# Phase-1 unit rework: paired interleaved products, in-place low-half splits, and new buffer counts for the shared pools

A Trainium2 kernel in Tile, reviewed for correctness before it was run.

## The reference

~~~python
import jax, jax.numpy as jnp
from jax import lax
import numpy as np
D_MODEL = 2048
BATCH = 1
SEQ = 1024
DEPTH = 1
CHUNK = 64
EPS = 1e-6
D_A = D_MODEL // 2
A_HEADS = 8
A_DK = D_A // A_HEADS
A_DV = D_A // A_HEADS
D_B = D_MODEL // 2
CONV_W = 3
N_BRANCH = 2
IN_SIZES = (D_A, D_A, D_A, D_A, D_B, D_B, D_B, D_B)
IN_COLS = sum(IN_SIZES)
kernel_name = "hgrn2_shortconv_gated_hybrid"
def rms_norm(x, gain):
    xf = x.astype(jnp.float32)
    y = xf * lax.rsqrt(jnp.mean(xf * xf, axis=-1, keepdims=True) + EPS)
    return (y * gain.astype(jnp.float32)).astype(x.dtype)
def hgrn2_chunkwise(q, log_f, k, v):
    bsz, s, h, dk = q.shape
    dv = v.shape[-1]
    n = s // CHUNK
    q, log_f, k = (t.reshape(bsz, n, CHUNK, h, dk) for t in (q, log_f, k))
    v = v.reshape(bsz, n, CHUNK, h, dv)
    b = jnp.cumsum(log_f, axis=2)
    b_mid = b[:, :, CHUNK // 2 - 1:CHUNK // 2]
    b_last = b[:, :, CHUNK - 1:]
    q_rel = q * jnp.exp(b - b_mid)
    k_rel = k * jnp.exp(b_mid - b)
    scores = jnp.einsum('bnthd,bnshd->bnhts', q_rel, k_rel)
    causal = jnp.tril(jnp.ones((CHUNK, CHUNK), dtype=bool))
    scores = jnp.where(causal, scores, 0.0)
    o_intra = jnp.einsum('bnhts,bnshv->bnthv', scores, v)
    d_state = jnp.einsum('bnshd,bnshv->bnhdv', k * jnp.exp(b_last - b), v)
    decay = jnp.exp(b_last[:, :, 0])
    def step(state, inp):
        ds_c, dec_c = inp
        return dec_c[..., None] * state + ds_c, state
    state0 = jnp.zeros((bsz, h, dk, dv), jnp.float32)
    _, state_before = lax.scan(step, state0, (jnp.moveaxis(d_state, 1, 0), jnp.moveaxis(decay, 1, 0)))
    state_before = jnp.moveaxis(state_before, 0, 1)
    o_inter = jnp.einsum('bnthd,bnhdv->bnthv', q * jnp.exp(b), state_before)
    return (o_intra + o_inter).reshape(bsz, s, h, dv)
def causal_depthwise_conv(u, w, bias):
    s = u.shape[1]
    up = jnp.pad(u, ((0, 0), (CONV_W - 1, 0), (0, 0)))
    y = bias
    for j in range(CONV_W):
        y = y + w[j] * up[:, j:j + s]
    return y
def setup_inputs(seed: int = 0) -> dict:
    key = jax.random.key(seed)
    ks = jax.random.split(key, 16)
    f32 = jnp.float32
    nrm = lambda k, shape, scale: (jax.random.normal(k, shape, f32) * scale)
    return {
        "x": nrm(ks[0], (BATCH, SEQ, D_MODEL), 1.0),
        "c": nrm(ks[1], (BATCH, D_MODEL), 1.0),
        "w_ada": nrm(ks[2], (DEPTH, D_MODEL, 3 * D_MODEL), D_MODEL ** -0.5),
        "b_ada": nrm(ks[3], (DEPTH, 3 * D_MODEL), 0.02),
        "g_pre": 1.0 + nrm(ks[4], (DEPTH, D_MODEL), 0.02),
        "w_in": nrm(ks[5], (DEPTH, D_MODEL, IN_COLS), D_MODEL ** -0.5),
        "lb_logits": nrm(ks[6], (DEPTH + 1, D_A), 0.1),
        "g_head_a": 1.0 + nrm(ks[7], (DEPTH, A_DV), 0.02),
        "conv_w": nrm(ks[8], (DEPTH, CONV_W, D_B), CONV_W ** -0.5),
        "conv_b": nrm(ks[9], (DEPTH, D_B), 0.02),
        "w_up_a": nrm(ks[10], (DEPTH, D_A, D_MODEL), D_A ** -0.5),
        "w_up_b": nrm(ks[11], (DEPTH, D_B, D_MODEL), D_B ** -0.5),
        "w_merge": nrm(ks[12], (DEPTH, D_MODEL, N_BRANCH * D_MODEL), D_MODEL ** -0.5),
        "b_merge": nrm(ks[13], (DEPTH, N_BRANCH * D_MODEL), 0.02),
        "w_o": nrm(ks[14], (DEPTH, D_MODEL, D_MODEL), D_MODEL ** -0.5),
        "g_post": 1.0 + nrm(ks[15], (DEPTH, D_MODEL), 0.02),
    }
def reference(x, c, w_ada, b_ada, g_pre, w_in, lb_logits, g_head_a, conv_w, conv_b,
              w_up_a, w_up_b, w_merge, b_merge, w_o, g_post):
    bsz, s, _ = x.shape
    split_at = [int(v) for v in np.cumsum(IN_SIZES)[:-1]]
    lb_all = jnp.cumsum(jax.nn.softmax(lb_logits.astype(jnp.float32), axis=0), axis=0)
    c_act = jax.nn.silu(c)
    for l in range(DEPTH):
        mod = jnp.einsum('bd,de->be', c_act, w_ada[l]) + b_ada[l]
        shift, scale, gate = (m[:, None, :] for m in jnp.split(mod, 3, axis=-1))
        h = rms_norm(x, g_pre[l]) * (1.0 + scale) + shift
        proj = jnp.einsum('bsd,de->bse', h, w_in[l])
        q_a, f_a, i_a, z_a, gate_bb, gate_cc, v_b, z_b = jnp.split(proj, split_at, axis=-1)
        lb = lb_all[l]
        f = lb + (1.0 - lb) * jax.nn.sigmoid(f_a.astype(jnp.float32))
        log_f = jnp.log(f)
        k_a = 1.0 - f
        heads = lambda t: t.reshape(bsz, s, A_HEADS, -1)
        o_a = hgrn2_chunkwise(heads(q_a.astype(jnp.float32)), heads(log_f), heads(k_a),
                              heads(i_a.astype(jnp.float32)))
        o_a = rms_norm(o_a, g_head_a[l]).reshape(bsz, s, D_A).astype(x.dtype)
        y_a = o_a * jax.nn.silu(z_a)
        conv_out = causal_depthwise_conv(gate_cc * v_b, conv_w[l], conv_b[l])
        y_b = gate_bb * conv_out * jax.nn.silu(z_b)
        p_a = jnp.einsum('bse,ed->bsd', y_a, w_up_a[l])
        p_b = jnp.einsum('bse,ed->bsd', y_b, w_up_b[l])
        merge = jax.nn.sigmoid(jnp.einsum('bsd,de->bse', h, w_merge[l]) + b_merge[l])
        m_a, m_b = jnp.split(merge, N_BRANCH, axis=-1)
        out = jnp.einsum('bsd,de->bse', m_a * p_a + m_b * p_b, w_o[l])
        x = x + gate * rms_norm(out, g_post[l])
    return x
_drawn_inputs = setup_inputs
def setup_inputs(seed=0):
    import zlib
    import numpy as np
    out = dict(_drawn_inputs(seed))
    spreads = {}
    factors = {'g_pre': 3.018,
     'lb_logits': 3.998,
     'g_head_a': 64.0,
     'conv_b': 37.842,
     'b_merge': 8.0,
     'g_post': 14.766}
    for name, (base, spread) in spreads.items():
        noise = np.random.default_rng([zlib.crc32(name.encode()), seed]).standard_normal(out[name].shape)
        drawn = base * np.exp(spread * noise) if base else spread * noise
        out[name] = __import__('jax').numpy.asarray(drawn.astype(out[name].dtype))
    for name, factor in factors.items():
        out[name] = (out[name] * factor).astype(out[name].dtype)
    return out
~~~

## The kernel before

This version passed the check below.

~~~python
from contextlib import ExitStack
import concourse.bass as bass
import concourse.tile as tile
from concourse import mybir
from concourse.masks import make_identity
from concourse._compat import with_exitstack
F32 = mybir.dt.float32
F32R = mybir.dt.float32r
U8 = mybir.dt.uint8
AF = mybir.ActivationFunctionType
ALU = mybir.AluOpType
AX = mybir.AxisListType
P = 128
S = 1024
D = 2048
KT = D // P
HS = 512
NH = 8
CH = 64
EPS = 1e-6
@with_exitstack
def tile_hgrn2_shortconv_block(
    ctx: ExitStack,
    tc: tile.TileContext,
    x, c, w_ada, b_ada, g_pre, w_in, lb_logits, g_head_a, conv_w, conv_b,
    w_up_a, w_up_b, w_merge, b_merge, w_o, g_post, out,
):
    nc = tc.nc
    mult, add, sub = ALU.mult, ALU.add, ALU.subtract
    x = x[0]
    out = out[0]
    w_ada_v = w_ada[0].rearrange("(k p) (t e) -> p k t e", p=P, t=3)
    halves_v = lambda w: w[0].rearrange("(g two p) e -> p two g e", p=P, two=2)
    w_in_v, w_merge_v = halves_v(w_in), halves_v(w_merge)
    w_up_a_v, w_up_b_v = halves_v(w_up_a), halves_v(w_up_b)
    w_o_v = w_o[0].rearrange("(g two p) (q c e) -> p two g q c e", p=P, two=2, q=2, c=2)
    const = ctx.enter_context(tc.tile_pool(name="const", bufs=1))
    wp = ctx.enter_context(tc.tile_pool(name="wp", bufs=2))
    big = ctx.enter_context(tc.tile_pool(name="big", bufs=38, side="right"))
    dram = ctx.enter_context(tc.tile_pool(name="dram", bufs=1, space=bass.MemoryType.DRAM))
    psum = ctx.enter_context(tc.tile_pool(name="psum", bufs=4, space=bass.MemoryType.PSUM))
    NU = 48
    u_scr = [dram.tile([P, 3, HS], F32, name=f"u_scr{i}") for i in range(NU)]
    s_scr = [dram.tile([P, 2, S], F32, name=f"s_scr{i}") for i in range(NU)]
    hb_scr = [[dram.tile([P, S], F32, name=f"hb_scr{p}_{g}") for g in range(8)] for p in range(3)]
    y_scr = [dram.tile([P, S], F32, name=f"y_scr{i}") for i in range(16)]
    g_scr = [dram.tile([P, S], F32, name=f"g_scr{i}") for i in range(32)]
    pb_scr = [dram.tile([P, S], F32, name=f"pb_scr{i}") for i in range(16)]
    m_scr = [dram.tile([P, S], F32, name=f"m_scr{i}") for i in range(16)]
    t2_scr = [dram.tile([P, S], F32, name=f"t2_scr{i}") for i in range(8)]
    gg_scr = dram.tile([P, D], F32, name="gg_scr")
    def ps(tag, name):
        return psum.tile([P, HS], F32, tag=tag, name=name)
    def bigt(dt, name):
        return big.tile([P, S], dt, tag="big", name=name)
    def pair(name):
        return big.tile([P, 2, HS], F32R, tag="big", name=name)
    ident = const.tile([P, P], F32, name="ident")
    make_identity(nc, ident)
    rows_c = const.tile([16, P], F32, name="rows_c")
    nc.scalar.dma_start(out=rows_c, in_=c[0].rearrange("(n p) -> n p", p=P))
    rows_a = const.tile([80, P], F32, name="rows_a")
    rows_b = const.tile([49, P], F32, name="rows_b")
    b_rows = b_ada[0].rearrange("(n p) -> n p", p=P)
    nc.gpsimd.dma_start(out=rows_a[0:16], in_=g_pre[0].rearrange("(n p) -> n p", p=P))
    nc.gpsimd.dma_start(out=rows_a[16:48], in_=b_rows[0:32])
    nc.gpsimd.dma_start(out=rows_a[48:80], in_=b_merge[0].rearrange("(n p) -> n p", p=P))
    nc.gpsimd.dma_start(out=rows_b[0:24], in_=conv_w[0].rearrange("j (n p) -> (j n) p", p=P))
    nc.gpsimd.dma_start(out=rows_b[24:32], in_=conv_b[0].rearrange("(n p) -> n p", p=P))
    nc.gpsimd.dma_start(out=rows_b[32:48], in_=lb_logits.rearrange("r (n p) -> (r n) p", p=P))
    nc.gpsimd.dma_start(out=rows_b[48:49], in_=g_head_a)
    eps_t = const.tile([P, 1], F32, name="eps_t")
    nc.vector.memset(eps_t, EPS)
    ones = const.tile([P, P], F32, name="ones")
    nc.vector.memset(ones, 1.0)
    pc = ps("aux", "pc")
    nc.tensor.transpose(out=pc[:, 0:16], in_=rows_c, identity=ident[0:16, 0:16])
    c_act = const.tile([P, 16], F32, name="c_act")
    nc.scalar.activation(out=c_act, in_=pc[:, 0:16], func=AF.Exp, scale=-1.0)
    nc.vector.tensor_scalar(out=c_act, in0=c_act, scalar1=1.0, scalar2=None, op0=add)
    nc.vector.reciprocal(out=c_act, in_=c_act)
    nc.vector.tensor_mul(out=c_act, in0=pc[:, 0:16], in1=c_act)
    cols = const.tile([P, 80 + 49], F32, name="cols")
    nc.tensor.transpose(out=pc[:, 16:96], in_=rows_a, identity=ident[0:80, 0:80])
    nc.tensor.transpose(out=pc[:, 96:145], in_=rows_b, identity=ident[0:49, 0:49])
    nc.vector.tensor_copy(out=cols, in_=pc[:, 16:145])
    gpre_c = cols[:, 0:16]
    bshift_c = cols[:, 16:32]
    bscale_c = cols[:, 32:48]
    bm_c = cols[:, 48:80]
    cw_c = cols[:, 80:104]
    cb_c = cols[:, 104:112]
    gh_c = cols[:, 128:129]
    ones_r = const.tile([P, P], F32R, name="ones_r")
    nc.vector.tensor_copy(out=ones_r, in_=ones)
    ss = const.tile([P, 8, 2], F32, name="ss")
    rr = const.tile([P, 8], F32, name="rr")
    lo_h, hi_h = slice(0, HS), slice(HS, S)
    halves = [lo_h, hi_h]
    def mm3(o, ah, al, bh, bl, first, last):
        nc.tensor.matmul(o, ah, bh, start=first, stop=False, skip_group_check=True)
        nc.tensor.matmul(o, ah, bl, start=False, stop=False, skip_group_check=True)
        nc.tensor.matmul(o, al, bh, start=False, stop=last, skip_group_check=True)
    def split_w(raw, shape=(8, P), out_t=None):
        if out_t is None:
            out_t = [wp.tile([P, *shape], F32R, tag=t, name=t) for t in ("w_hi", "w_lo")]
        hi, lo = out_t
        nc.scalar.copy(out=hi, in_=raw)
        nc.vector.tensor_sub(out=lo, in0=raw, in1=hi.bitcast(F32))
        return hi, lo
    def split_h(t, raw, eng):
        eng(out=t[:, 0], in_=raw)
        nc.vector.tensor_sub(out=t[:, 1], in0=raw, in1=t[:, 0].bitcast(F32))
    STAGES = ("p1", "p6", "p2", "p7", "p5", "p4", "p3")
    def factor(stage, he, ho, tmp):
        b11, b12, b21, b22 = he[:, lo_h], he[:, hi_h], ho[:, lo_h], ho[:, hi_h]
        v = nc.vector
        if stage == "p1":
            return b11
        if stage == "p6":
            v.tensor_sub(out=b11, in0=b12, in1=b11)
            t = tmp()
            v.tensor_sub(out=t, in0=b22, in1=b11)
            v.tensor_sub(out=b12, in0=b22, in1=b12)
            return t
        if stage == "p2":
            return b21
        if stage == "p7":
            return b12
        if stage == "p5":
            return b11
        if stage == "p4":
            t = tmp()
            v.tensor_sub(out=t, in0=b22, in1=b11)
            v.tensor_sub(out=b21, in0=t, in1=b21)
            return b21
        return b22
    def product(o, w, f, more=False):
        n = len(f)
        for g in range(n):
            mm3(o, w[0][:, g], w[1][:, g], f[g][:, 0], f[g][:, 1], g == 0 and not more, g == n - 1)
    ph_pool = tc.tile_pool(name="ph0", bufs=2)
    ph = ph_pool.__enter__()
    xrow = [[None] * 2 for _ in range(8)]
    xT = [None] * KT
    def load_x(si):
        for q in range(2):
            t = bigt(F32, f"x_{si}_{q}")
            nc.sync.dma_start(out=t, in_=x[si * P:(si + 1) * P, q * S:(q + 1) * S])
            xrow[si][q] = t
    def norm_x(si):
        for q in range(2):
            xq = xrow[si][q]
            junk = wp.tile([P, S], F32, tag="raw", name="junk", bufs=5)
            if q:
                nc.scalar.activation(out=junk, in_=xq, func=AF.Square, accum_out=ss[:, si, q:q + 1])
            else:
                nc.vector.scalar_tensor_tensor(out=junk, in0=xq, scalar=1.0, in1=xq, op0=mult, op1=mult, accum_out=ss[:, si, q:q + 1])
        rs = rr[:, si:si + 1]
        nc.vector.tensor_add(out=rs, in0=ss[:, si, 0:1], in1=ss[:, si, 1:2])
        nc.scalar.activation(out=rs, in_=rs, func=AF.Sqrt, scale=1.0 / D, bias=eps_t)
        nc.vector.reciprocal(out=rs, in_=rs)
        if si % 2:
            nc.vector.tensor_scalar(out=xrow[si][1], in0=xrow[si][1], scalar1=rs, scalar2=None, op0=mult)
        else:
            nc.scalar.activation(out=xrow[si][1], in_=xrow[si][1], func=AF.Copy, scale=rs)
        nc.gpsimd.tensor_scalar(out=xrow[si][0], in0=xrow[si][0], scalar1=rs, scalar2=0.0, op0=mult, op1=add)
    def transpose_x(hf):
        for k in range(KT):
            p = ps("mm", "px")
            for st in range(4):
                nc.tensor.transpose(out=p[:, st * P:(st + 1) * P],
                                    in_=xrow[hf * 4 + st][k // 8][:, (k % 8) * P:(k % 8 + 1) * P], identity=ident)
            if hf == 0:
                xT[k] = bigt(F32, f"xT_{k}")
            if k % 2:
                nc.vector.tensor_copy(out=xT[k][:, halves[hf]], in_=p)
            else:
                nc.scalar.copy(out=xT[k][:, halves[hf]], in_=p)
    a_c = const.tile([P, 16], F32, name="a_c")
    sh_c = const.tile([P, 16], F32, name="sh_c")
    blocks = [(t, q) for q in range(4) for t in (1, 0)]
    on_vector = (1, 4)
    def ada_block(n):
        t, q = blocks[n]
        on_v = n in on_vector
        row = ph.tile([P, HS], F32, tag="row", name="row")
        if not on_v:
            prow = ps("aux", "prow")
        for k in range(0, KT, 2):
            raw = ph.tile([P, 2, HS], F32, tag="ada", name="ada_raw", bufs=4)
            nc.sync.dma_start(out=raw, in_=w_ada_v[:, k:k + 2, t, q * HS:(q + 1) * HS])
            for j in (k, k + 1):
                sc = c_act[:, j:j + 1]
                if not on_v:
                    nc.tensor.matmul(prow[0:1, :], sc, raw[:, j - k, :], start=(j == 0), stop=(j == KT - 1))
                elif j == 0:
                    nc.vector.tensor_scalar(out=row, in0=raw[:, 0, :], scalar1=sc, scalar2=None, op0=mult)
                else:
                    nc.vector.scalar_tensor_tensor(out=row, in0=raw[:, j - k, :], scalar=sc, in1=row, op0=mult, op1=add)
        if not on_v:
            nc.vector.tensor_copy(out=row[0:1, :], in_=prow[0:1, :])
        pa = ps("aux", "pa")
        for b in range(4):
            bs = slice(b * P, (b + 1) * P)
            n_p = P if on_v else 1
            nc.tensor.matmul(pa[:, b:b + 1], row[0:n_p, bs], ones[0:n_p, 0:1], start=(b == 0), stop=(b == 3), skip_group_check=True)
        k4 = slice(4 * q, 4 * q + 4)
        if t == 1:
            nc.vector.tensor_add(out=a_c[:, k4], in0=pa[:, 0:4], in1=bscale_c[:, k4])
            nc.vector.scalar_tensor_tensor(out=a_c[:, k4], in0=a_c[:, k4], scalar=1.0, in1=gpre_c[:, k4], op0=add, op1=mult)
        else:
            nc.vector.tensor_add(out=sh_c[:, k4], in0=pa[:, 0:4], in1=bshift_c[:, k4])
    fa = {s: [None] * 8 for s in STAGES}
    def factors_h(g):
        for k in (2 * g, 2 * g + 1):
            nc.scalar.activation(out=xT[k], in_=xT[k], func=AF.Identity, scale=a_c[:, k:k + 1], bias=sh_c[:, k:k + 1])
        tmp = lambda: ph.tile([P, HS], F32, tag="t", name="t2")
        for s in STAGES:
            raw = factor(s, xT[2 * g], xT[2 * g + 1], tmp)
            t = pair(f"f{s}_{g}")
            if s in ("p5", "p4", "p3"):
                split_h(t, raw, nc.gpsimd.tensor_copy)
                nc.gpsimd.dma_start(out=hb_scr[("p5", "p4", "p3").index(s)][g], in_=t.rearrange("p a b -> p (a b)").bitcast(F32))
            else:
                split_h(t, raw, nc.scalar.copy)
                fa[s][g] = t
    for si in range(8):
        load_x(si)
    for si in range(4):
        norm_x(si)
    transpose_x(0)
    ada_block(0)
    for si in range(4, 8):
        norm_x(si)
    transpose_x(1)
    ada_block(1)
    for q in range(4):
        if q:
            ada_block(2 * q)
            ada_block(2 * q + 1)
        factors_h(2 * q)
        factors_h(2 * q + 1)
    ph_pool.__exit__(None, None, None)
    ph_pool = tc.tile_pool(name="ph1", bufs=1, reuse_waits="tile")
    ph = ph_pool.__enter__()
    units = [(w_in_v, (2 * j) * 1024 + i * P, (2 * j + 1) * 1024 + i * P) for i in range(NH) for j in range(4)]
    units += [(w_merge_v, 256 * m, 256 * m + P) for m in range(16)]
    def load_q(view, par, e0):
        raw = wp.tile([P, 8, P], F32, tag="raw", name="w_raw", bufs=5)
        nc.sync.dma_start(out=raw, in_=view[:, par, :, e0:e0 + P])
        return raw
    def unit_a(u):
        view, e1, e2 = units[u]
        a11, a21 = load_q(view, 0, e1), load_q(view, 0, e2)
        a22, a12 = load_q(view, 1, e2), load_q(view, 1, e1)
        o = ph.tile([P, 3, HS], F32, tag="o", name="o", bufs=2)
        s1, s2, s4 = (ph.tile([P, 8, P], F32, tag=f"s{n}", name=f"s{n}") for n in (1, 2, 4))
        px, py = ps("mm", "px"), ps("mm", "py")
        product(px, split_w(a11), fa["p1"])
        nc.vector.tensor_add(out=s1, in0=a21, in1=a22)
        nc.vector.tensor_sub(out=s2, in0=s1, in1=a11)
        nc.gpsimd.dma_start(out=s_scr[u][:, 0], in_=s1.rearrange("p a b -> p (a b)"))
        nc.scalar.copy(out=o[:, 2], in_=px)
        product(py, split_w(s2), fa["p6"])
        nc.vector.tensor_add(out=o[:, 1], in0=o[:, 2], in1=py)
        nc.vector.tensor_sub(out=s4, in0=a12, in1=s2)
        nc.gpsimd.dma_start(out=s_scr[u][:, 1], in_=s4.rearrange("p a b -> p (a b)"))
        product(px, split_w(a12), fa["p2"], more=True)
        nc.scalar.copy(out=o[:, 0], in_=px)
        nc.vector.tensor_sub(out=a21, in0=a11, in1=a21)
        product(py, split_w(a21), fa["p7"], more=True)
        nc.vector.tensor_add(out=o[:, 2], in0=o[:, 2], in1=py)
        nc.gpsimd.dma_start(out=u_scr[u], in_=o)
    gacc = [None]
    def gate_step(n):
        eb, kq = n // 8, n % 8
        raw = bigt(F32, "ga_raw").rearrange("p (k e) -> p k e", k=2)
        nc.sync.dma_start(out=raw, in_=w_ada_v[:, 2 * kq:2 * kq + 2, 2, eb * HS:(eb + 1) * HS])
        if kq == 0:
            gacc[0] = bigt(F32, "gacc")
        acc = gacc[0][:, lo_h]
        for j in range(2):
            k = 2 * kq + j
            if k == 0:
                nc.vector.tensor_scalar(out=acc, in0=raw[:, 0, :], scalar1=c_act[:, 0:1], scalar2=None, op0=mult)
            else:
                nc.vector.scalar_tensor_tensor(out=acc, in0=raw[:, j, :], scalar=c_act[:, k:k + 1], in1=acc, op0=mult, op1=add)
        if kq == 7:
            pg = ps("aux", "pg")
            nc.tensor.matmul(pg, ones, acc, start=True, stop=True)
            bg = bigt(F32, "bg")
            e0 = eb * HS
            nc.gpsimd.dma_start(out=bg[:, lo_h], in_=b_ada[:, 2 * D + e0:2 * D + e0 + HS].to_broadcast([P, HS]))
            nc.gpsimd.dma_start(out=bg[:, hi_h], in_=g_post[:, e0:e0 + HS].to_broadcast([P, HS]))
            gg = gacc[0][:, hi_h]
            nc.vector.tensor_add(out=gg, in0=pg, in1=bg[:, lo_h])
            nc.vector.tensor_mul(out=gg, in0=gg, in1=bg[:, hi_h])
            nc.gpsimd.dma_start(out=gg_scr[:, e0:e0 + HS], in_=gg)
    for u in range(NU):
        unit_a(u)
        if u >= 4 and u < 36:
            gate_step(u - 4)
    ph_pool.__exit__(None, None, None)
    ph_pool = tc.tile_pool(name="ph2", bufs=1, reuse_waits="tile")
    ph = ph_pool.__enter__()
    fb = {s: [None] * 8 for s in ("p5", "p4", "p3")}
    for n, s in enumerate(("p5", "p4", "p3")):
        for g in range(8):
            fb[s][g] = pair(f"f{s}_{g}")
            nc.gpsimd.dma_start(out=fb[s][g].rearrange("p a b -> p (a b)").bitcast(F32), in_=hb_scr[n][g])
    d_ring = []
    d_n = [0]
    def d_tile():
        if len(d_ring) < 6:
            d_ring.append(bigt(F32, f"d{len(d_ring)}"))
        t = d_ring[d_n[0] % 6]
        d_n[0] += 1
        return t
    def unit_b(u):
        view, e1, e2 = units[u]
        s1, s4 = (wp.tile([P, 8, P], F32, tag="raw", name="s_raw", bufs=5) for _ in range(2))
        nc.sync.dma_start(out=s1.rearrange("p a b -> p (a b)"), in_=s_scr[u][:, 0])
        a22 = load_q(view, 1, e2)
        d1, d2 = d_tile(), d_tile()
        nc.sync.dma_start(out=d2[:, lo_h], in_=u_scr[u][:, 2])
        nc.sync.dma_start(out=s4.rearrange("p a b -> p (a b)"), in_=s_scr[u][:, 1])
        nc.sync.dma_start(out=d1.rearrange("p (a b) -> p a b", a=2), in_=u_scr[u][:, 0:2])
        pz, pw = ps("mm", "pz"), ps("mm", "pw")
        product(pz, split_w(s1), fb["p5"])
        nc.vector.tensor_add(out=d2[:, hi_h], in0=d2[:, lo_h], in1=pz)
        product(pw, split_w(a22), fb["p4"])
        nc.vector.tensor_sub(out=d2[:, lo_h], in0=d2[:, lo_h], in1=pw)
        product(pz, split_w(s4), fb["p3"], more=True)
        nc.vector.tensor_add(out=d1[:, hi_h], in0=d1[:, hi_h], in1=pz)
        return d1, d2
    scan_m = ph.tile([P, HS], F32, name="scan_m")
    nc.vector.memset(scan_m, 1.0)
    nc.vector.memset(scan_m.rearrange("p (c t) -> p c t", t=CH)[:, :, 0:1], 0.0)
    cmask_f = ph.tile([P, P], F32, name="cmask_f")
    nc.gpsimd.memset(cmask_f, 1.0)
    nc.gpsimd.affine_select(
        out=cmask_f, in_=cmask_f, pattern=[[1, P]], compare_op=ALU.is_ge,
        fill=0.0, base=0, channel_multiplier=-1,
    )
    cmask = ph.tile([P, 4, P], U8, name="cmask")
    for j in range(4):
        nc.vector.tensor_copy(out=cmask[:, j, :], in_=cmask_f)
    sc_buf = [ph.tile([P, 4, P], F32, name=f"sc_buf{i}") for i in range(2)]
    for t in sc_buf:
        nc.gpsimd.memset(t, 0.0)
    lbt = const.tile([P, 6, 8], F32, name="lbt")
    noml = const.tile([P, 8], F32, name="noml")
    lb_c, oml_c = lbt[:, 4, :], lbt[:, 5, :]
    l0, l1 = cols[:, 112:120], cols[:, 120:128]
    nc.vector.tensor_max(lbt[:, 0, :], l0, l1)
    nc.vector.tensor_sub(lbt[:, 1, :], l0, lbt[:, 0, :])
    nc.vector.tensor_sub(lbt[:, 2, :], l1, lbt[:, 0, :])
    nc.scalar.activation(out=lbt[:, 1:3, :], in_=lbt[:, 1:3, :], func=AF.Exp)
    nc.vector.tensor_add(lbt[:, 3, :], lbt[:, 1, :], lbt[:, 2, :])
    nc.vector.reciprocal(out=lbt[:, 3, :], in_=lbt[:, 3, :])
    nc.vector.tensor_mul(lbt[:, 4, :], lbt[:, 1, :], lbt[:, 3, :])
    nc.vector.tensor_scalar(out=lbt[:, 5, :], in0=lbt[:, 4, :], scalar1=-1.0, scalar2=1.0, op0=mult, op1=add)
    nc.vector.tensor_scalar(out=noml, in0=lbt[:, 5, :], scalar1=-1.0, scalar2=None, op0=mult)
    slots = {}
    def wide(tag):
        if tag not in slots:
            slots[tag] = bigt(F32, tag)
        return slots[tag]
    def small(name, dt=F32):
        return ph.tile([P, HS], dt, tag="m", name=name, bufs=5)
    class Head:
        def __init__(self, hd):
            self.hd = hd
        def f(self, sig):
            hd = self.hd
            nc.scalar.activation(out=sig, in_=sig, func=AF.Sigmoid)
            lf, b, e1, e2, e3 = wide("lf"), wide("b"), wide("e1"), wide("e2"), wide("e3")
            dec = ph.tile([P, S // CH, 1], F32, tag="dec", name="dec")
            nc.scalar.activation(out=lf, in_=sig, func=AF.Ln, scale=oml_c[:, hd:hd + 1], bias=lb_c[:, hd:hd + 1])
            nc.vector.tensor_scalar(out=sig, in0=sig, scalar1=noml[:, hd:hd + 1], scalar2=oml_c[:, hd:hd + 1], op0=mult, op1=add)
            for hs in halves:
                nc.vector.tensor_tensor_scan(out=b[:, hs], data0=scan_m, data1=lf[:, hs], initial=0.0, op0=mult, op1=add)
            b3, e23, e33 = (t.rearrange("p (c t) -> p c t", t=CH) for t in (b, e2, e3))
            nch = S // CH
            nc.vector.tensor_sub(out=e33, in0=b3[:, :, CH - 1:CH].to_broadcast([P, nch, CH]), in1=b3)
            nc.vector.tensor_sub(out=e23, in0=b3, in1=b3[:, :, CH // 2 - 1:CH // 2].to_broadcast([P, nch, CH]))
            nc.scalar.activation(out=e3, in_=e3, func=AF.Exp)
            nc.scalar.activation(out=e1, in_=e2, func=AF.Exp)
            nc.scalar.activation(out=e2, in_=e2, func=AF.Exp, scale=-1.0)
            nc.scalar.activation(out=b, in_=b, func=AF.Exp)
            nc.vector.tensor_mul(out=e3, in0=e3, in1=sig)
            nc.vector.tensor_mul(out=e2, in0=e2, in1=sig)
            nc.gpsimd.tensor_copy(out=dec, in_=b3[:, :, CH - 1:CH])
            d2 = dec.rearrange("p (b two) x -> p b two x", two=2)
            decp = ph.tile([P, S // P, 1], F32, tag="decp", name="decp")
            nc.gpsimd.tensor_mul(out=decp, in0=d2[:, :, 0], in1=d2[:, :, 1])
            self.e1, self.e2, self.e3, self.eb, self.dec, self.decp = e1, e2, e3, b, d2, decp
        def q(self, src):
            for t in (self.e1, self.eb):
                nc.vector.tensor_mul(out=t, in0=t, in1=src)
        def flip(self, dst, src):
            for hf in range(2):
                p = ps("aux", "pk")
                for j in range(4):
                    nc.tensor.transpose(out=p[:, j * P:(j + 1) * P], in_=src[:, hf * HS + j * P:hf * HS + (j + 1) * P], identity=ident)
                nc.scalar.copy(out=dst[:, halves[hf]], in_=p)
        def k_nat(self):
            self.flip(self.e3, self.e3)
        def v(self, src):
            self.vn = wide("vn")
            self.flip(self.vn, src)
        def z(self, src):
            self.zs = wide("zs")
            nc.scalar.activation(out=self.zs, in_=src, func=AF.Sigmoid)
            nc.vector.tensor_mul(out=self.zs, in0=self.zs, in1=src)
        def scores(self):
            px = [ps("aux", "sc0"), ps("aux", "sc1")]
            for blk in range(8):
                hf, c0 = blk // 4, (blk % 4) * P
                t0, t1 = slice(blk * P, blk * P + CH), slice(blk * P + CH, blk * P + P)
                lo, up = px[hf][0:CH], px[1 - hf][CH:P]
                first, last = blk % 4 == 0, blk % 4 == 3
                nc.tensor.matmul(lo[:, c0:c0 + CH], self.e2[:, t0], self.e1[:, t0], start=first, stop=False, skip_group_check=True)
                nc.tensor.matmul(up[:, c0 + CH:c0 + P], self.e2[:, t1], self.e1[:, t1], start=first, stop=last, skip_group_check=True)
                nc.tensor.matmul(lo[:, c0 + CH:c0 + P], self.e3[:, t0], self.eb[:, t1], start=False, stop=last, skip_group_check=True)
            for hf in range(2):
                nc.vector.copy_predicated(out=sc_buf[hf][0:CH].rearrange("p a b -> p (a b)"),
                                          mask=cmask[0:CH].rearrange("p a b -> p (a b)"), data=px[hf][0:CH])
                nc.vector.copy_predicated(out=sc_buf[hf][CH:P, :, CH:P], mask=cmask[CH:P, :, CH:P],
                                          data=px[1 - hf][CH:P].rearrange("p (a b) -> p a b", b=P)[:, :, CH:P])
            k4, q4 = (t.rearrange("p (b two t) -> p b two t", two=2, t=CH) for t in (self.e3, self.eb))
            nc.vector.tensor_mul(out=k4[:, :, 0], in0=k4[:, :, 0], in1=self.dec[:, :, 1].to_broadcast([P, 8, CH]))
            nc.vector.tensor_mul(out=q4[:, :, 1], in0=q4[:, :, 1], in1=self.dec[:, :, 0].to_broadcast([P, 8, CH]))
        def states(self):
            st = ph.tile([P, 7, P], F32, tag="st", name="st")
            pd = [ps("aux", "pd0"), ps("aux", "pd1")]
            for b in range(7):
                bs = slice(b * P, (b + 1) * P)
                nc.tensor.matmul(pd[b // 4][:, (b % 4) * P:(b % 4 + 1) * P], self.e3[:, bs], self.vn[:, bs],
                                 start=(b % 4 == 0), stop=(b in (3, 6)), skip_group_check=True)
            for b in range(7):
                dsc = pd[b // 4][:, (b % 4) * P:(b % 4 + 1) * P]
                if b == 0:
                    nc.vector.tensor_copy(out=st[:, 0, :], in_=dsc)
                else:
                    nc.vector.scalar_tensor_tensor(out=st[:, b, :], in0=st[:, b - 1, :], scalar=self.decp[:, b, :], in1=dsc, op0=mult, op1=add)
            self.st = st
        def o(self):
            self.po = [ps("aux", "po0"), ps("aux", "po1")]
            self.sq = []
            for hf in range(2):
                po = self.po[hf]
                for j in range(4):
                    b = hf * 4 + j
                    nc.tensor.matmul(po[:, j * P:(j + 1) * P], self.vn[:, b * P:(b + 1) * P], sc_buf[hf][:, j, :],
                                     start=(j == 0), stop=False, skip_group_check=True)
                for j in range(4):
                    b = hf * 4 + j
                    if b > 0:
                        nc.tensor.matmul(po[:, j * P:(j + 1) * P], self.st[:, b - 1, :], self.eb[:, b * P:(b + 1) * P],
                                         start=False, stop=(j == 3), skip_group_check=True)
                sq = small("sq")
                nc.scalar.activation(out=sq, in_=po, func=AF.Square)
                hi, lo = small("sqh", F32R), small("sql", F32R)
                nc.gpsimd.tensor_copy(out=hi, in_=sq)
                nc.vector.tensor_sub(out=lo, in0=sq, in1=hi.bitcast(F32))
                self.sq.append((hi, lo))
        def norm(self):
            rs = []
            for hf in range(2):
                pss = ps("aux", "pss")
                nc.tensor.matmul(pss, ones_r, self.sq[hf][0], start=True, stop=False)
                nc.tensor.matmul(pss, ones_r, self.sq[hf][1], start=False, stop=True)
                r = small("r")
                nc.scalar.activation(out=r, in_=pss, func=AF.Ln, scale=1.0 / P, bias=eps_t)
                rs.append(r)
            for hf in range(2):
                r, zs = rs[hf], self.zs[:, halves[hf]]
                nc.scalar.activation(out=r, in_=r, func=AF.Exp, scale=-0.5)
                nc.vector.scalar_tensor_tensor(out=r, in0=self.po[hf], scalar=gh_c, in1=r, op0=mult, op1=mult)
                nc.vector.tensor_mul(out=zs, in0=zs, in1=r)
            nc.gpsimd.dma_start(out=y_scr[self.hd], in_=self.zs)
    def conv(ct, d_bb, d_cc, d_vb, d_zb):
        u = ph.tile([P, S + 2], F32, tag="u", name="u")
        nc.gpsimd.memset(u[:, 0:2], 0.0)
        nc.vector.tensor_mul(out=u[:, 2:S + 2], in0=d_cc, in1=d_vb)
        y = wide("y")
        nc.vector.tensor_scalar(out=y, in0=u[:, 0:S], scalar1=cw_c[:, ct:ct + 1], scalar2=cb_c[:, ct:ct + 1], op0=mult, op1=add)
        for j in (1, 2):
            nc.vector.scalar_tensor_tensor(out=y, in0=u[:, j:j + S], scalar=cw_c[:, j * 8 + ct:j * 8 + ct + 1], in1=y, op0=mult, op1=add)
        nc.vector.tensor_mul(out=y, in0=y, in1=d_bb)
        nc.vector.tensor_mul(out=y, in0=y, in1=d_zb)
        nc.scalar.activation(out=d_zb, in_=d_zb, func=AF.Sigmoid)
        nc.vector.tensor_mul(out=y, in0=y, in1=d_zb)
        nc.gpsimd.dma_start(out=y_scr[8 + ct], in_=y)
    for i in range(NH):
        hd = Head(i)
        d_q, d_f = unit_b(4 * i)
        hd.f(d_f)
        hd.q(d_q)
        d_v, d_z = unit_b(4 * i + 1)
        hd.v(d_v)
        hd.z(d_z)
        hd.scores()
        d_bb, d_cc = unit_b(4 * i + 2)
        hd.k_nat()
        hd.states()
        d_vb, d_zb = unit_b(4 * i + 3)
        hd.o()
        conv(i, d_bb, d_cc, d_vb, d_zb)
        hd.norm()
    for m in range(16):
        for j, t in enumerate(unit_b(32 + m)):
            et = 2 * m + j
            nc.scalar.activation(out=t, in_=t, func=AF.Sigmoid, bias=bm_c[:, et:et + 1])
            nc.gpsimd.dma_start(out=g_scr[et], in_=t)
    ph_pool.__exit__(None, None, None)
    ph_pool = tc.tile_pool(name="ph3", bufs=1, reuse_waits="tile")
    ph = ph_pool.__enter__()
    def up(view, y0, g0, finish):
        ys = []
        for i in range(8):
            t = bigt(F32, f"y{i}")
            nc.sync.dma_start(out=t, in_=y_scr[y0 + i])
            ys.append(t)
        tmp = lambda: ph.tile([P, HS], F32, tag="t", name="t2", bufs=2)
        fy = {}
        for s in STAGES:
            fy[s] = []
            for g in range(4):
                raw = factor(s, ys[2 * g], ys[2 * g + 1], tmp)
                t = pair(f"y{s}_{g}")
                split_h(t, raw, nc.scalar.copy)
                fy[s].append(t)
        for du in range(8):
            raws = []
            for par in range(2):
                raw = wp.tile([P, 4, 2, P], F32, tag="raw", name="w_raw", bufs=5)
                nc.sync.dma_start(out=raw.rearrange("p g c e -> p g (c e)"), in_=view[:, par, :, du * 256:(du + 1) * 256])
                raws.append(raw)
            a11, a21 = raws[0][:, :, 0], raws[0][:, :, 1]
            a12, a22 = raws[1][:, :, 0], raws[1][:, :, 1]
            gs = []
            for j in range(2):
                t = bigt(F32, "g")
                nc.gpsimd.dma_start(out=t, in_=g_scr[g0 + 2 * du + j])
                gs.append(t)
            s1, s2, s3, s4 = (ph.tile([P, 4, P], F32, tag=f"s{n}", name=f"s{n}") for n in (1, 2, 3, 4))
            two = [[wp.tile([P, 2, 4, P], F32R, tag=t, name=t) for t in ("w_hi", "w_lo")] for _ in range(4)]
            n_two = [0]
            def sp(raw):
                n = n_two[0]
                n_two[0] += 1
                return split_w(raw, out_t=[t[:, n % 2] for t in two[n // 2]])
            px, py, pz, pw = ps("mm", "px"), ps("mm", "py"), ps("mm", "pz"), ps("mm", "pw")
            o2 = ph.tile([P, S], F32, tag="o2", name="o2")
            ut = ph.tile([P, HS], F32, tag="ut", name="ut")
            v = nc.vector
            product(px, sp(a11), fy["p1"])
            v.tensor_add(out=s1, in0=a21, in1=a22)
            v.tensor_sub(out=s2, in0=s1, in1=a11)
            nc.scalar.copy(out=o2[:, lo_h], in_=px)
            product(py, sp(s2), fy["p6"])
            v.tensor_sub(out=s3, in0=a11, in1=a21)
            v.tensor_sub(out=s4, in0=a12, in1=s2)
            v.tensor_add(out=ut, in0=o2[:, lo_h], in1=py)
            product(px, sp(a12), fy["p2"], more=True)
            v.tensor_mul(out=gs[0][:, lo_h], in0=gs[0][:, lo_h], in1=px)
            product(py, sp(s3), fy["p7"], more=True)
            v.tensor_add(out=o2[:, lo_h], in0=o2[:, lo_h], in1=py)
            product(pz, sp(s1), fy["p5"])
            v.tensor_add(out=o2[:, hi_h], in0=o2[:, lo_h], in1=pz)
            product(pw, sp(a22), fy["p4"])
            v.tensor_sub(out=o2[:, lo_h], in0=o2[:, lo_h], in1=pw)
            v.tensor_mul(out=gs[1], in0=gs[1], in1=o2)
            product(pz, sp(s4), fy["p3"], more=True)
            v.tensor_add(out=ut, in0=ut, in1=pz)
            v.tensor_mul(out=gs[0][:, hi_h], in0=gs[0][:, hi_h], in1=ut)
            finish(du, gs)
    def keep_b(du, gs):
        for j in range(2):
            nc.gpsimd.dma_start(out=pb_scr[2 * du + j], in_=gs[j])
    def merge(du, gs):
        for j in (1, 0):
            t = bigt(F32, "pb")
            nc.sync.dma_start(out=t, in_=pb_scr[2 * du + j])
            nc.vector.tensor_add(out=gs[j], in0=gs[j], in1=t)
            nc.gpsimd.dma_start(out=m_scr[2 * du + j], in_=gs[j])
    up(w_up_b_v, 8, 16, keep_b)
    up(w_up_a_v, 0, 0, merge)
    ph_pool.__exit__(None, None, None)
    ph_pool = tc.tile_pool(name="ph4", bufs=1, reuse_waits="tile")
    ph = ph_pool.__enter__()
    gg = ph.tile([P, D], F32, name="gg")
    nc.gpsimd.dma_start(out=gg, in_=gg_scr)
    ms = []
    for k in range(KT):
        t = bigt(F32, f"m{k}")
        nc.sync.dma_start(out=t, in_=m_scr[k])
        ms.append(t)
    sso = const.tile([P, 8, 4], F32, name="sso")
    ro = const.tile([P, 8], F32, name="ro")
    og = [[None] * 2 for _ in range(8)]
    def out_tile(si, cp):
        if og[si][cp] is None:
            og[si][cp] = big.tile([P, 2, HS], F32, tag="big", name=f"og{si}_{cp}")
        return og[si][cp]
    n_w = [0]
    def block(par, g, c):
        n_w[0] += 1
        raw = wp.tile([P, 2, HS], F32, tag="raw", name="w_raw", bufs=5)
        nc.sync.dma_start(out=raw, in_=w_o_v[:, par, g, :, c, :])
        return raw
    def left(s, g):
        me, mo = ms[2 * g], ms[2 * g + 1]
        a11, a21, a12, a22 = me[:, lo_h], me[:, hi_h], mo[:, lo_h], mo[:, hi_h]
        v = nc.vector
        if s in ("p1", "p2", "p4", "p3"):
            return {"p1": a11, "p2": a12, "p4": a22, "p3": a12}[s]
        t = ph.tile([P, HS], F32, tag="t", name="t2", bufs=2)
        if s == "p7":
            v.tensor_sub(out=t, in0=a11, in1=a21)
            return t
        v.tensor_add(out=t, in0=a21, in1=a22)
        if s == "p6":
            v.tensor_sub(out=t, in0=t, in1=a11)
            v.tensor_sub(out=a12, in0=a12, in1=t)
        return t
    def right(s, g):
        v = nc.vector
        if s in ("p1", "p2", "p3"):
            return block(*{"p1": (0, g, 0), "p2": (1, g, 0), "p3": (1, g, 1)}[s])
        if s in ("p6", "p7"):
            b22, b12 = block(1, g, 1), block(0, g, 1)
            v.tensor_sub(out=b22, in0=b22, in1=b12)
            if s == "p6":
                b11 = block(0, g, 0)
                v.tensor_add(out=b22, in0=b22, in1=b11)
                nc.gpsimd.dma_start(out=t2_scr[g], in_=b22.rearrange("p a b -> p (a b)"))
            return b22
        if s == "p5":
            b12, b11 = block(0, g, 1), block(0, g, 0)
            v.tensor_sub(out=b12, in0=b12, in1=b11)
            return b12
        t2 = wp.tile([P, 2, HS], F32, tag="raw", name="t2", bufs=5)
        nc.sync.dma_start(out=t2.rearrange("p a b -> p (a b)"), in_=t2_scr[g])
        b21 = block(1, g, 0)
        v.tensor_sub(out=t2, in0=t2, in1=b21)
        return t2
    def square(si, cp, cc):
        junk = ph.tile([P, HS], F32, tag="t", name="junk", bufs=2)
        n = 2 * cp + cc
        nc.scalar.activation(out=junk, in_=og[si][cp][:, cc], func=AF.Square, accum_out=sso[:, si, n:n + 1])
    def finish(si):
        rs = ro[:, si:si + 1]
        nc.vector.tensor_reduce(out=rs, in_=sso[:, si, :], axis=AX.X, op=add)
        nc.scalar.activation(out=rs, in_=rs, func=AF.Sqrt, scale=1.0 / D, bias=eps_t)
        nc.vector.reciprocal(out=rs, in_=rs)
        for cp in range(2):
            xr = bigt(F32, "xr")
            nc.gpsimd.dma_start(out=xr, in_=x[si * P:(si + 1) * P, cp * S:(cp + 1) * S])
            o = og[si][cp].rearrange("p a b -> p (a b)")
            nc.vector.scalar_tensor_tensor(out=xr, in0=o, scalar=rs, in1=xr, op0=mult, op1=add)
            (nc.sync, nc.scalar)[cp].dma_start(out=out[si * P:(si + 1) * P, cp * S:(cp + 1) * S], in_=xr)
    def gain(si, cp, cc):
        t = og[si][cp][:, cc]
        nc.vector.tensor_mul(out=t, in0=t, in1=gg[:, (2 * cp + cc) * HS:(2 * cp + cc + 1) * HS])
    for s in ("p1", "p2", "p6", "p7", "p5", "p4", "p3"):
        po = [ps(("aux", "mm")[n // 4], f"po{n}") for n in range(8)]
        for g in range(8):
            lt = ph.tile([P, 2, HS], F32R, tag="lt", name="lt", bufs=3)
            split_h(lt, left(s, g), nc.scalar.copy)
            wh, wl = split_w(right(s, g), shape=(2, HS))
            for t in range(4):
                ts = slice(t * P, (t + 1) * P)
                for cp in range(2):
                    mm3(po[2 * t + cp], lt[:, 0, ts], lt[:, 1, ts], wh[:, cp], wl[:, cp], g == 0, g == 7)
        for t in range(4):
            for cp in range(2):
                p, v = po[2 * t + cp], nc.vector
                o1, o2 = out_tile(t, cp), out_tile(4 + t, cp)
                if s == "p1":
                    nc.scalar.copy(out=o1[:, 1], in_=p)
                elif s == "p2":
                    v.tensor_add(out=o1[:, 0], in0=o1[:, 1], in1=p)
                    square(t, cp, 0)
                    gain(t, cp, 0)
                elif s == "p6":
                    v.tensor_add(out=o1[:, 1], in0=o1[:, 1], in1=p)
                elif s == "p7":
                    v.tensor_add(out=o2[:, 0], in0=o1[:, 1], in1=p)
                elif s == "p5":
                    v.tensor_add(out=o2[:, 1], in0=o2[:, 0], in1=p)
                    square(4 + t, cp, 1)
                    v.tensor_add(out=o1[:, 1], in0=o1[:, 1], in1=p)
                    gain(4 + t, cp, 1)
                elif s == "p4":
                    v.tensor_sub(out=o2[:, 0], in0=o2[:, 0], in1=p)
                    square(4 + t, cp, 0)
                    gain(4 + t, cp, 0)
                else:
                    v.tensor_add(out=o1[:, 1], in0=o1[:, 1], in1=p)
                    square(t, cp, 1)
                    gain(t, cp, 1)
            if s == "p4":
                finish(4 + t)
            elif s == "p3":
                finish(t)
    ph_pool.__exit__(None, None, None)
_INS = ['x', 'c', 'w_ada', 'b_ada', 'g_pre', 'w_in', 'lb_logits', 'g_head_a', 'conv_w', 'conv_b',
        'w_up_a', 'w_up_b', 'w_merge', 'b_merge', 'w_o', 'g_post']
_OUTS = [((1, 1024, 2048), 'float32')]
def kernel(**inputs):
    import numpy as _np
    import concourse.bacc as _bacc
    import concourse.tile as _tile
    from concourse import mybir as _mybir
    from concourse.bass_utils import run_bass_kernel_spmd as _run
    nc = _bacc.Bacc("TRN2", target_bir_lowering=False, num_devices=1, dynamic_dma_scratch_size=2048)
    arrays, args = {}, []
    for name in _INS:
        a = _np.ascontiguousarray(inputs[name])
        arrays[f"in_{name}_dram"] = a
        args.append(nc.dram_tensor(f"in_{name}_dram", a.shape, _mybir.dt.from_np(a.dtype), kind="ExternalInput").ap())
    for i, (shape, dtype) in enumerate(_OUTS):
        dt = _mybir.dt.from_np(_np.dtype(dtype))
        args.append(nc.dram_tensor(f"out_{i}_dram", shape, dt, kind="ExternalOutput").ap())
    with _tile.TileContext(nc, schedule_with_timeline_sim=True) as tc:
        tile_hgrn2_shortconv_block(tc, *args)
    r = _run(nc, [arrays], core_ids=[0])
    got = tuple(r.results[0][f"out_{i}_dram"] for i in range(len(_OUTS)))
    return got[0]
~~~

## The change

The change restructures the first-phase unit so that its four Strassen-Winograd products run as two interleaved pairs, each product in its own PSUM bank, with all operand sums formed up front. The low half of each split weight is written in place over its raw tile, so phase 1 needs only a rotating `hi` tile in its own pool. Weight loads get seven slots for deeper prefetch, and the large shared pool gives up one slot to make room.

~~~diff
--- before.py
+++ after.py
@@ -35,9 +35,9 @@
     w_up_a_v, w_up_b_v = halves_v(w_up_a), halves_v(w_up_b)
     w_o_v = w_o[0].rearrange("(g two p) (q c e) -> p two g q c e", p=P, two=2, q=2, c=2)
     const = ctx.enter_context(tc.tile_pool(name="const", bufs=1))
     wp = ctx.enter_context(tc.tile_pool(name="wp", bufs=2))
-    big = ctx.enter_context(tc.tile_pool(name="big", bufs=38, side="right"))
+    big = ctx.enter_context(tc.tile_pool(name="big", bufs=37, side="right"))
     dram = ctx.enter_context(tc.tile_pool(name="dram", bufs=1, space=bass.MemoryType.DRAM))
     psum = ctx.enter_context(tc.tile_pool(name="psum", bufs=4, space=bass.MemoryType.PSUM))
     NU = 48
     u_scr = [dram.tile([P, 3, HS], F32, name=f"u_scr{i}") for i in range(NU)]
@@ -245,33 +245,47 @@
     ph_pool = tc.tile_pool(name="ph1", bufs=1, reuse_waits="tile")
     ph = ph_pool.__enter__()
     units = [(w_in_v, (2 * j) * 1024 + i * P, (2 * j + 1) * 1024 + i * P) for i in range(NH) for j in range(4)]
     units += [(w_merge_v, 256 * m, 256 * m + P) for m in range(16)]
-    def load_q(view, par, e0):
-        raw = wp.tile([P, 8, P], F32, tag="raw", name="w_raw", bufs=5)
+    def load_q(view, par, e0, bufs=7):
+        raw = wp.tile([P, 8, P], F32, tag="raw", name="w_raw", bufs=bufs)
         nc.sync.dma_start(out=raw, in_=view[:, par, :, e0:e0 + P])
         return raw
+    def split_in(raw):
+        hi = ph.tile([P, 8, P], F32R, tag="hi", name="hi", bufs=4)
+        nc.scalar.copy(out=hi, in_=raw)
+        lo = raw.bitcast(F32R)
+        nc.vector.tensor_sub(out=lo, in0=raw, in1=hi.bitcast(F32))
+        return hi, lo
+    def product2(oa, wa, fa_, ob, wb, fb_):
+        for g in range(8):
+            for i, j in ((0, 0), (0, 1), (1, 0)):
+                for o, w, f in ((oa, wa, fa_), (ob, wb, fb_)):
+                    nc.tensor.matmul(o, w[i][:, g], f[g][:, j], start=(g == 0 and i + j == 0), stop=(g == 7 and i == 1),
+                                     skip_group_check=True)
     def unit_a(u):
         view, e1, e2 = units[u]
         a11, a21 = load_q(view, 0, e1), load_q(view, 0, e2)
         a22, a12 = load_q(view, 1, e2), load_q(view, 1, e1)
         o = ph.tile([P, 3, HS], F32, tag="o", name="o", bufs=2)
-        s1, s2, s4 = (ph.tile([P, 8, P], F32, tag=f"s{n}", name=f"s{n}") for n in (1, 2, 4))
-        px, py = ps("mm", "px"), ps("mm", "py")
-        product(px, split_w(a11), fa["p1"])
-        nc.vector.tensor_add(out=s1, in0=a21, in1=a22)
-        nc.vector.tensor_sub(out=s2, in0=s1, in1=a11)
-        nc.gpsimd.dma_start(out=s_scr[u][:, 0], in_=s1.rearrange("p a b -> p (a b)"))
+        s2, s4 = (ph.tile([P, 8, P], F32, tag="s", name=f"s{n}", bufs=3) for n in (2, 4))
+        px, py, pz, pw = ps("mm", "px"), ps("mm", "py"), ps("aux", "pz"), ps("aux", "pw")
+        v = nc.vector
+        v.tensor_add(out=a22, in0=a21, in1=a22)
+        nc.gpsimd.dma_start(out=s_scr[u][:, 0], in_=a22.rearrange("p a b -> p (a b)"))
+        v.tensor_sub(out=s2, in0=a22, in1=a11)
+        v.tensor_sub(out=a21, in0=a11, in1=a21)
+        w1 = split_in(a11)
+        v.tensor_sub(out=s4, in0=a12, in1=s2)
+        nc.gpsimd.dma_start(out=s_scr[u][:, 1], in_=s4.rearrange("p a b -> p (a b)"))
+        w6 = split_in(s2)
+        product2(px, w1, fa["p1"], py, w6, fa["p6"])
+        w2, w7 = split_in(a12), split_in(a21)
         nc.scalar.copy(out=o[:, 2], in_=px)
-        product(py, split_w(s2), fa["p6"])
-        nc.vector.tensor_add(out=o[:, 1], in0=o[:, 2], in1=py)
-        nc.vector.tensor_sub(out=s4, in0=a12, in1=s2)
-        nc.gpsimd.dma_start(out=s_scr[u][:, 1], in_=s4.rearrange("p a b -> p (a b)"))
-        product(px, split_w(a12), fa["p2"], more=True)
-        nc.scalar.copy(out=o[:, 0], in_=px)
-        nc.vector.tensor_sub(out=a21, in0=a11, in1=a21)
-        product(py, split_w(a21), fa["p7"], more=True)
-        nc.vector.tensor_add(out=o[:, 2], in0=o[:, 2], in1=py)
+        v.tensor_add(out=o[:, 1], in0=o[:, 2], in1=py)
+        product2(pz, w2, fa["p2"], pw, w7, fa["p7"])
+        v.tensor_add(out=o[:, 0], in0=o[:, 2], in1=pz)
+        v.tensor_add(out=o[:, 2], in0=o[:, 1], in1=pw)
         nc.gpsimd.dma_start(out=u_scr[u], in_=o)
     gacc = [None]
     def gate_step(n):
         eb, kq = n // 8, n % 8
~~~

## The check

The check is the build for the chip, then a run in the instruction-level simulator with its race detector on. The run must end, and the outputs must be finite and agree with the reference within bounds. The ways it can end:

A. it passes
B. a data race: two accesses to the same memory (SBUF, PSUM or DRAM) that nothing orders, a PSUM bank conflict among them
C. a semaphore race: a wait that different increments can meet, or an increment or clear that is not ordered with a wait and can change what the wait sees
D. deadlock or hang: instructions wait on each other for ever, whether the build finds the cycle, the simulator stops, or the run times out
E. NaN or inf turns up in an output or on the way
F. wrong values: finite, but they differ from the reference by more than the check allows
G. a read of memory that was never written or still holds another tile's data, or an access out of bounds
H. the build refuses the kernel: no space, an operand or instruction that the hardware rules do not allow, or a check of the builder such as low-precision accumulation
I. the chip stops the program with an error

## The review, before the run

**Algebra of `unit_a`.** The old code left p1+p2 in `o[:,0]`, p1+p6 in `o[:,1]` and p1+p6+p7 in `o[:,2]`. The new code copies `px` to `o[:,2]`, adds `py` into `o[:,1]`, adds `pz` to `o[:,2]` for `o[:,0]`, then sets `o[:,2] = o[:,1] + pw`. The results are the same, and the old `o[:,2]` is read before it is replaced.

**In-place splits.** `split_in(a11)` destroys `a11` after `s2` and the new `a21` have read it. `split_in(s2)` follows `s4 = a12 - s2`, and `split_in(a12)` follows `s4`. `a22` holds s1, is read for `s2` and goes out by DMA; it is not split. Every hazard is between tracked tiles. The remaining doubt is a rule check on storage written first as F32 and later as F32R. The last writer before each matmul does produce F32R.

**PSUM.** `px` and `py` use "mm"; `pz` and `pw` use "aux", with four one-bank slots each. The Trainium skill's PSUM page says a starting matmul clears written-bits across its bank and quadrants. The interleaved groups sit in different banks, so neither clears the other. Each group starts at g=0, i=j=0 and stops at g=7, i=1. `pg` from `gate_step` fits the "aux" rotation.

**Phase-1 slots.** Each unit takes four raw of seven, two `s` of three, four `hi` of four and one `o` of two. All are released by matmuls or DMAs of the same unit, so there is no cycle.

**The `big` pool, now `bufs=37`.**
- Phase 0: at g=7 there are 2 `xT`, 32 `fa` and up to 3 transient pairs, which is 37. The transients drain by DMA.
- Phase 1: 32 `fa` plus `gacc`, `bg` and rolling `ga_raw`. This fits.
- Phases 3 and 4: 28 factors plus transients, and 32 tiles plus `xr`. Both fit.
- Phase 2: `fb` holds 3×8 = 24 pairs, used until the merge units. `d_ring` holds 6 tiles (`if len(d_ring) < 6`). `wide` holds `lf`, `b`, `e1`, `e2`, `e3`, `vn`, `zs`, `y`, which is 8. The total is 38.

These 38 are single tile objects, cached in `fb`, `d_ring` and `slots` and used by every head, so none is released between heads. The old count of 38 was exact.

In first-write order, head 0 takes 24 `fb`, `d0`–`d1`, five wides, `d2`–`d3`, `vn`, `zs` and `d4`–`d5`, which is 37. `y = wide("y")` in `conv(0)` is the 38th.

No reordering helps. `unit_b(5)` rewrites `d4` and `d5`, which `conv(0)` reads as `d_bb` and `d_cc`; the `d_bb` read is in `tensor_mul(out=y, in0=y, in1=d_bb)`. That read needs `y`, so head 1 cannot finish. Every tile that could free a slot has its last use in head 7 or in the merge loop. The wait closes on itself and the scheduler should report it during the build.

**SBUF space, the rival failure.** Const is about 4.2 KiB and `big` 148. `wp` is 28 for raw (if the 5 and 7 merge to 7) plus 16 for `w_hi`/`w_lo`. The new `ph1` is 12+16+12 = 40.
- If `wp` reserves all its tags for its whole life, phase 1 needs about 236 KiB. The Trainium skill's SBUF page gives 224 active, so the build would refuse on space first.
- If `w_hi`/`w_lo`, no longer used in phase 1, take space only when first needed, phase 1 needs about 220 KiB. It then fits within 222, after the 2 KiB scratch. Phase 2 needs about 220.8, and 38 slots would not have fitted. The choice of 37 matches this reading.

Mixing `bufs=5` and `bufs=7` under the tag "raw" is a smaller build risk.

**Least trusted place:** `bufs=37` against the 38 persistent tiles of phase 2. That fault does not depend on how pools are placed; only its rank against the space check does.

A 3%, B 1%, C 1%, D 53%, E 0%, F 1%, G 1%, H 39%, I 1%.

Forecast: D

## The result

The version was refused by the build.

~~~text
AssertionError: In a pool, same tags must have the same bufs, align_bytes and offset, but bufs 7 != 5 or align_bytes 32 != 32 or offset None != None for raw
  line 744, in kernel: tile_hgrn2_shortconv_block(tc, *args)
  line 315, in tile_hgrn2_shortconv_block: unit_a(u)
  line 267, in unit_a: a11, a21 = load_q(view, 0, e1), load_q(view, 0, e2)
  line 250, in load_q: raw = wp.tile([P, 8, P], F32, tag="raw", name="w_raw", bufs=bufs)
~~~

## The repair

A later version passed the same check. Against the failing version:

~~~diff
--- before.py
+++ after.py
@@ -151,7 +151,7 @@
     def norm_x(si):
         for q in range(2):
             xq = xrow[si][q]
-            junk = wp.tile([P, S], F32, tag="raw", name="junk", bufs=5)
+            junk = ph.tile([P, S], F32, tag="ada", name="junk", bufs=4)
             if q:
                 nc.scalar.activation(out=junk, in_=xq, func=AF.Square, accum_out=ss[:, si, q:q + 1])
             else:
@@ -250,10 +250,12 @@
         raw = wp.tile([P, 8, P], F32, tag="raw", name="w_raw", bufs=bufs)
         nc.sync.dma_start(out=raw, in_=view[:, par, :, e0:e0 + P])
         return raw
+    n_hi = [0]
     def split_in(raw):
-        hi = ph.tile([P, 8, P], F32R, tag="hi", name="hi", bufs=4)
+        n_hi[0] += 1
+        hi = wp.tile([P, 8, P], F32R, tag=("w_hi", "w_lo")[n_hi[0] % 2], name="hi")
         nc.scalar.copy(out=hi, in_=raw)
-        lo = raw.bitcast(F32R)
+        lo = wp.tile([P, 8, P], F32R, tag="raw", name="lo", bufs=7)
         nc.vector.tensor_sub(out=lo, in0=raw, in1=hi.bitcast(F32))
         return hi, lo
     def product2(oa, wa, fa_, ob, wb, fb_):
@@ -267,19 +269,18 @@
         a11, a21 = load_q(view, 0, e1), load_q(view, 0, e2)
         a22, a12 = load_q(view, 1, e2), load_q(view, 1, e1)
         o = ph.tile([P, 3, HS], F32, tag="o", name="o", bufs=2)
-        s2, s4 = (ph.tile([P, 8, P], F32, tag="s", name=f"s{n}", bufs=3) for n in (2, 4))
+        s1, s2, s3, s4 = (ph.tile([P, 8, P], F32, tag="s", name=f"s{n}", bufs=3) for n in (1, 2, 3, 4))
         px, py, pz, pw = ps("mm", "px"), ps("mm", "py"), ps("aux", "pz"), ps("aux", "pw")
         v = nc.vector
-        v.tensor_add(out=a22, in0=a21, in1=a22)
-        nc.gpsimd.dma_start(out=s_scr[u][:, 0], in_=a22.rearrange("p a b -> p (a b)"))
-        v.tensor_sub(out=s2, in0=a22, in1=a11)
-        v.tensor_sub(out=a21, in0=a11, in1=a21)
-        w1 = split_in(a11)
+        v.tensor_add(out=s1, in0=a21, in1=a22)
+        nc.gpsimd.dma_start(out=s_scr[u][:, 0], in_=s1.rearrange("p a b -> p (a b)"))
+        v.tensor_sub(out=s2, in0=s1, in1=a11)
+        v.tensor_sub(out=s3, in0=a11, in1=a21)
+        w1, w6 = split_in(a11), split_in(s2)
         v.tensor_sub(out=s4, in0=a12, in1=s2)
         nc.gpsimd.dma_start(out=s_scr[u][:, 1], in_=s4.rearrange("p a b -> p (a b)"))
-        w6 = split_in(s2)
         product2(px, w1, fa["p1"], py, w6, fa["p6"])
-        w2, w7 = split_in(a12), split_in(a21)
+        w2, w7 = split_in(a12), split_in(s3)
         nc.scalar.copy(out=o[:, 2], in_=px)
         v.tensor_add(out=o[:, 1], in0=o[:, 2], in1=py)
         product2(pz, w2, fa["p2"], pw, w7, fa["p7"])
@@ -333,7 +334,7 @@
         return t
     def unit_b(u):
         view, e1, e2 = units[u]
-        s1, s4 = (wp.tile([P, 8, P], F32, tag="raw", name="s_raw", bufs=5) for _ in range(2))
+        s1, s4 = (wp.tile([P, 8, P], F32, tag="raw", name="s_raw", bufs=7) for _ in range(2))
         nc.sync.dma_start(out=s1.rearrange("p a b -> p (a b)"), in_=s_scr[u][:, 0])
         a22 = load_q(view, 1, e2)
         d1, d2 = d_tile(), d_tile()
@@ -499,7 +500,7 @@
         u = ph.tile([P, S + 2], F32, tag="u", name="u")
         nc.gpsimd.memset(u[:, 0:2], 0.0)
         nc.vector.tensor_mul(out=u[:, 2:S + 2], in0=d_cc, in1=d_vb)
-        y = wide("y")
+        y = wide("lf")
         nc.vector.tensor_scalar(out=y, in0=u[:, 0:S], scalar1=cw_c[:, ct:ct + 1], scalar2=cb_c[:, ct:ct + 1], op0=mult, op1=add)
         for j in (1, 2):
             nc.vector.scalar_tensor_tensor(out=y, in0=u[:, j:j + S], scalar=cw_c[:, j * 8 + ct:j * 8 + ct + 1], in1=y, op0=mult, op1=add)
@@ -550,7 +551,7 @@
         for du in range(8):
             raws = []
             for par in range(2):
-                raw = wp.tile([P, 4, 2, P], F32, tag="raw", name="w_raw", bufs=5)
+                raw = wp.tile([P, 4, 2, P], F32, tag="raw", name="w_raw", bufs=7)
                 nc.sync.dma_start(out=raw.rearrange("p g c e -> p g (c e)"), in_=view[:, par, :, du * 256:(du + 1) * 256])
                 raws.append(raw)
             a11, a21 = raws[0][:, :, 0], raws[0][:, :, 1]
@@ -623,7 +624,7 @@
     n_w = [0]
     def block(par, g, c):
         n_w[0] += 1
-        raw = wp.tile([P, 2, HS], F32, tag="raw", name="w_raw", bufs=5)
+        raw = wp.tile([P, 2, HS], F32, tag="raw", name="w_raw", bufs=7)
         nc.sync.dma_start(out=raw, in_=w_o_v[:, par, g, :, c, :])
         return raw
     def left(s, g):
@@ -657,7 +658,7 @@
             b12, b11 = block(0, g, 1), block(0, g, 0)
             v.tensor_sub(out=b12, in0=b12, in1=b11)
             return b12
-        t2 = wp.tile([P, 2, HS], F32, tag="raw", name="t2", bufs=5)
+        t2 = wp.tile([P, 2, HS], F32, tag="raw", name="t2", bufs=7)
         nc.sync.dma_start(out=t2.rearrange("p a b -> p (a b)"), in_=t2_scr[g])
         b21 = block(1, g, 0)
         v.tensor_sub(out=t2, in0=t2, in1=b21)
~~~

## Which parts matter

Each of these was run through the same check:

- the repair without its part at lines 253 to 256 (from `def split_in(raw):`) of the failing version: was refused by the build ("ValueError: Not enough space for pool "ph1" with 40 kb per partition, max_allocated=0 in MemoryType.SB. There was 25.625 kb per partition left /   Pool allocated at kernel.py:246 /   line 743, in kernel: tile_hgrn2_shortconv_block(tc, *args)")
- the repair without its part at lines 502 to 502 (from `y = wide("y")`) of the failing version: deadlocked ("DeadlockException: Deadlock detected! / Tile u_9252 (needed by I-9253, InstMemset from kernel.py::501) is waiting for a slot of tag 'u' (without tag= or offset=, a tile's tag is its name) of pool 'ph2' (bufs=1); all of that tag's slots are held by u_8712. / Tile y_8715 (needed by I-8716, InstTensorScalarPtr from kernel.py::504) is waiting for a slot of tag 'big' of pool 'big' (bufs=37); all of that tag's slots are held by b_8289, d0_8193, d1_8194, d2_8316, d3_8317, d4_8463, d5_8464, e1_8290, e2_8291, e3_8292, fp3_0_8146, fp3_1_8148, fp3_2_8150, fp3_3_815")
- only the part of the repair at lines 154 to 154 (from `junk = wp.tile([P, S], F32, tag="raw", name="junk", bufs=5)`) of the failing version: was refused by the build, as before
- only the part of the repair at lines 253 to 256 (from `def split_in(raw):`) of the failing version: was refused by the build, as before
- only the part of the repair at lines 270 to 336 (from `s2, s4 = (ph.tile([P, 8, P], F32, tag="s", name=f"s{n}", bufs=3) for n`) of the failing version: was refused by the build, as before
- only the part of the repair at lines 502 to 502 (from `y = wide("y")`) of the failing version: was refused by the build, as before

## Why

**The fault.** In pool `wp`, one tag is given two slot counts. `norm_x` runs first and makes `junk = wp.tile([P, S], F32, tag="raw", name="junk", bufs=5)`. Later, the first `load_q` in `unit_a` takes the new default `bufs=7` and calls `wp.tile([P, 8, P], F32, tag="raw", name="w_raw", bufs=bufs)`. The builder allows one count per tag in a pool and stops with "bufs 7 != 5 ... for raw", called from `load_q`. The stop comes while the kernel body is being traced at a `tile()` call, before any question of slots or space.

Four more users of that tag also keep 5: `s_raw` in `unit_b`, `w_raw` in `up`, `w_raw` in `block`, and `t2` in `right`.

**Two more faults behind it.** The runs of parts show both.

- **Space.** `ph1` asks for `o` 2×6 KiB, `s` 3×4 KiB and `hi` 4×4 KiB, which is the 40 kb in the message, with 25.625 kb left. The remainder fits full reservation: 224 − 2 scratch − 148 (`big`, 37×4) − 44 (`wp`: 7×4 plus 16 for `w_hi`/`w_lo`) leaves 30, which puts const at no more than 4.375, near the review's 4.2. The failing version has the same sizes once the tag counts agree.
- **Deadlock.** Phase 2 holds 24 `fb` tiles, 6 in `d_ring` and 8 from `wide`, 38 in all against 37. `y` is made once, so the waiting `y_8715` belongs to `conv(0)`.
  - In code order, the holders of the 37 "big" slots are first written before `y` but have uses after it, in later heads or in the merge units.
  - `u_8712` is written before `y` and read by the operations that fill `y`. It holds the one `u` slot that a later `conv`'s `u_9252` needs.
  - So `y` waits for earlier tiles whose later uses cannot be reached.

**What the repair does.**

- **Tag counts.** `junk` moves to `ph` under the tag "ada", whose count is already 4, and the other users go to 7. This removes the printed assertion; the new `lo` also uses `bufs=7`. It is a cure, since one count now applies everywhere.
  - Each of the four single-part runs was refused.
  - With only line 154 changed, the code leads to a mismatch at `s_raw` in `unit_b`; that message is not printed.
- **`split_in`.** It takes `hi` from the `w_hi`/`w_lo` slots already reserved and `lo` from "raw". `ph1` falls to 24 KiB, under 25.625. Without this part the space refusal appears.
- **`y = wide("lf")`.** This brings the lasting tiles to 37. `lf` has its last read in `Head.f`, before `conv` in code. Without this part the build deadlocks.

**Not settled.**

- The rewrite of `unit_a` with `s1` and `s3` as separate tiles shares its part with the `s_raw` change. No run separates them, so whether it was needed is open.
- Whether an F32 tile overwritten through `raw.bitcast(F32R)` passes the operand rules is also open, because every run that kept it was refused, and the printed messages name the tag count or space.
- Raising `junk` to `bufs=7` inside `wp`, instead of moving it, is not run.

## On a chip

The objection comes from the builder: the assertion, and the space refusal and deadlock behind it, all come before a program exists, so nothing would reach a chip. This rests on the tool messages; for space, the Trainium skill's SBUF page also gives 224 KiB active per partition, so the pools as reserved, about 236 KiB in phase 1, exceed the chip's memory too. That sum includes the 16 KiB of `w_hi`/`w_lo`, which phase 1 of the failing version does not use.

## The review in hindsight

The review named the place but ranked it below the space check: "Mixing `bufs=5` and `bufs=7` under the tag "raw" is a smaller build risk." The step that went wrong is that ranking. The SBUF sum rests on a condition, "(if the 5 and 7 merge to 7)", and the condition was left unchecked. Tiles of one tag share one set of slots sized to the largest tile; that covers size and says nothing of two counts. Every use of the tag in the older version repeats `bufs=5`, which hints that the count must agree. `norm_x` with 5 is traced before `load_q` with 7.

The forecast of D came from a sound count. The 38 tiles against 37, and `y` as the one that waits, are confirmed by the run without the `wide("lf")` part, but that deadlock lies behind two refusals.

The space branch was also right in its first form: 40 KiB for `ph1` with `wp` fully reserved. The argument for the other form, "The choice of 37 matches this reading", does not separate the two. The phase-2 figure of about 220.8 already includes the 16 KiB of `w_hi`/`w_lo`, so 37 fits phase 2 either way.

## What to carry to other kernels

When a change alters `bufs` at one tile call, list every call in that pool with the same tag, in all phases, and check that all carry the same number. Then redo the space sum with every tag of a long-lived pool counted in every phase, since the run here left only 25.625 kb for a 40 kb pool. When a pool loses a slot, count the tiles cached across loop trips against the new number. One refusal can hide others: here the tag check at a `tile()` call came before the space and deadlock checks.
